# A change to a kernel

A Trainium2 kernel in raw Bass. Each change is traced through the code before it is run; then its result is given, and at the end why.

## The inputs

From the reference program:

~~~python
D_MODEL = 1024
BATCH = 1
SEQ = 1024
DEPTH = 1
MLA_HEADS = 8
QK_NOPE = 64
QK_ROPE = 32
V_HEAD = 64
Q_LORA = 256
KV_LORA = 128
ROPE_THETA = 10000.0
Q_BLOCK = 128
MLA_WIDTH = MLA_HEADS * V_HEAD
RWKV_HEADS = 8
RWKV_HEAD = 64
RWKV_WIDTH = RWKV_HEADS * RWKV_HEAD
DECAY_LORA = 64
A_LORA = 64
GATE_LORA = 128
GN_EPS = 64e-5
N_BRANCHES = 2
MIX_WIDTH = MLA_WIDTH + RWKV_WIDTH
FFN_HIDDEN = 2816
CONV_WIDTH = 3
NORM_EPS = 1e-6
MLA_COLS = Q_LORA + KV_LORA + QK_ROPE
RWKV_COLS = 3 * RWKV_WIDTH + A_LORA + 2 * DECAY_LORA + 2 * GATE_LORA
GATE_COLS = N_BRANCHES * D_MODEL
IN_COLS = MLA_COLS + RWKV_COLS + GATE_COLS
N_MIXERS = 4
D_FF = 4 * D_MODEL
RMS_EPS = 1e-6
CONV_KERNEL = 31
SHORT_CONV = 3
FOX_HEADS = 16
FOX_HEAD_DIM = D_MODEL // FOX_HEADS
GLA_HEADS = 4
GLA_DK = D_MODEL // 2
GLA_DV = D_MODEL
GLA_DK_HEAD = GLA_DK // GLA_HEADS
GLA_DV_HEAD = GLA_DV // GLA_HEADS
GLA_GATE_RANK = 16
GLA_TAU = 16.0
GLA_CHUNK = 64
_drawn_inputs = setup_inputs
def setup_inputs(seed=0):
    out = dict(first_inputs(seed))
    for name, value in second_inputs(seed + 1).items():
        if name != "x":
            out[name + "_2"] = value
    return out
def setup_inputs(seed=0):
    import zlib
    import numpy as np
    out = dict(_drawn_inputs(seed))
    spreads = {}
    factors = {'b_gate': 3.178,
     'q_a_norm_g': 8.0,
     'kv_a_norm_g': 8.0,
     'qn_norm_g': 8.0,
     'qr_norm_g': 8.0,
     'kn_norm_g': 8.0,
     'kr_norm_g': 8.0,
     'w2': 64.0,
     'a0': 14.144,
     'ln_x_b': 30.069,
     'ffn_conv_b': 19.98,
     'a_b_in_2': 67.212,
     'a_conv_b_2': 59.531,
     'a_ln_b_2': 86.914,
     'a_b_out_2': 60.801,
     'a2': 3.703,
     'k_k': 24.317,
     'k_a': 8.0,
     'r_k': 4.833,
     'ln_x_g': 8.0,
     'norm_ffn_g': 5.502,
     'mix_norm_2': 26.4,
     'mlp_norm_2': 3.738,
     'a_ln_g_2': 32.294}
    for name, (base, spread) in spreads.items():
        noise = np.random.default_rng([zlib.crc32(name.encode()), seed]).standard_normal(out[name].shape)
        drawn = base * np.exp(spread * noise) if base else spread * noise
        out[name] = __import__('jax').numpy.asarray(drawn.astype(out[name].dtype))
    for name, factor in factors.items():
        out[name] = (out[name] * factor).astype(out[name].dtype)
    return out
~~~

## The kernel

This version passes the check below. Parts that the changes do not touch are left out, as marked.

~~~python
import math
import numpy as np
import concourse.bass as bass
from concourse import mybir
F32 = mybir.dt.float32
F32R = mybir.dt.float32r
I32 = mybir.dt.int32
OP = mybir.AluOpType
AF = mybir.ActivationFunctionType
AX = mybir.AxisListType.X
S = 1024
KB = 1024
KAPPA = math.exp(-0.5)
VC = {}
def _vcols():
    at = 0
# ... lines 17 to 25 left out
CC = {}
def _ccols():
    at = 0
# ... lines 29 to 40 left out
    c[:, CC["id64"]:CC["id64"] + 64] = np.tile(np.eye(64), (2, 1))
# ... lines 42 to 75 left out
TILES = (0, 7, 1, 6, 2, 5, 3, 4)
ATT = 0.49
# ... lines 78 to 80 left out
    def up(self, *key):
        self.n += 1
        if self.fixed:
            assert self.value[key] == self.n, (self.sem.name, key)
        else:
            assert key not in self.value, (self.sem.name, key)
            self.value[key] = self.n
        return self.sem, 1
    def by(self, *key):
        return self.sem, self.value[key] if self.fixed else 1
# ... lines 91 to 94 left out
class Landings:
    def __init__(self, nc, name, n):
        self.sems, self.value, self.k, self.fixed = [nc.alloc_semaphore(f"{name}{i}") for i in range(n)], {}, 0, False
    def up(self, *key):
        i, self.k = self.k, self.k + 1
        at = (self.sems[i % len(self.sems)], 16 * (i // len(self.sems) + 1))
        if self.fixed:
            assert self.value[key][1] == at[1], key
        else:
            assert key not in self.value, key
            self.value[key] = at
        return at[0], 16
    def before(self):
        return [(self.sems[self.k % len(self.sems)], 16 * (self.k // len(self.sems)))] if self.k >= len(self.sems) else []
    def by(self, *key):
        return self.value[key] if self.fixed else (self.sems[0], 16)
# ... lines 111 to 119 left out
        self.aps, self.free, self.k, self.at = aps, [[] for _ in aps], 0, {}
    def take(self, key, *empties):
        i, self.k = self.k % len(self.aps), self.k + 1
        before, self.free[i], self.at[key] = self.free[i], list(empties), i
        return self.aps[i], [sig.by(*k) for sig, *k in before]
    def bank(self, *key):
        return self.aps[self.at.get(key, 0)]
# ... lines 127 to 129 left out
    def then_inc(self, sem, n):
        pass
    def wait_ge(self, sem, n):
        pass
# ... lines 134 to 137 left out
def build(nc, A, out):
    base = -(-nc.sbuf_base // 64) * 64
    def sb(name, kb, shape, dt=F32):
        return nc.alloc_sbuf_tensor_at(name, shape, dt, offset=base + int(kb * 1024))
# ... lines 142 to 155 left out
    ps = nc.alloc_psum_tensor("ps", [128, 4096], F32)
    bank = [ps[:, 512 * i:512 * (i + 1)] for i in range(8)]
# ... lines 158 to 167 left out
    def K(name, n, o=0):
        return cc[:, CC[name] + o:CC[name] + o + n]
    def vec(name, i=0, p0=0, p1=128):
        return vc[p0:p1, VC[name] + i:VC[name] + i + 1]
    ident, ones = K("ident", 128), K("ones", 128)
# ... lines 173 to 579 left out
        for m, src in enumerate((QN, KN)):
# ... lines 581 to 740 left out
    NF = 10
    rwf = dram("rwf", [8, 128, NF * 512])
# ... lines 743 to 745 left out
    t_pre, v_pre, a_pre, g_pre, d_f = signals("t_pre"), signals("v_pre"), signals("a_pre"), signals("g_pre"), landings("d_f", 8)
    LO = (("a", 0, 128, 0, 0), ("yf", 0, 128, 0, 4), ("yb", 0, 64, 1, 1), ("gf", 0, 128, 2, 2), ("gb", 0, 128, 3, 3))
    def row(name):
# ... lines 749 to 756 left out
    def pre_pe(e):
        empty = {"r": (a_pre, "r"), "k": (v_pre, "k"), "v": (a_pre, "v"), "a": (v_pre, "a0"), "yf": (v_pre, "w0f"),
# ... lines 759 to 827 left out
    def pre_pool(e):
        for n in range(8):
# ... lines 830 to 840 left out
            e.tensor_tensor(f[:, 5, :], w[:, 6, :], row("ln_b"), OP.add).then_inc(*g_pre.up(n, "bonus"))
            e.wait_ge(*g_pre.by(n, "bonus"))
            e.wait_ge(*a_pre.by(n, "wb"))
            e.dma_start(rwf[TILES[n]], f[:, :, :].rearrange("p f c -> p (f c)")).then_inc(*d_f.up(n))
# ... lines 845 to 849 left out
    L2 = [[sb(f"L2{d}{i}", ((164, 170), (148, 176))[d][i], [128, 3, 512]) for i in range(2)] for d in range(2)]
    wring = banks(bank[0:4])
    t_w, v_w, a_w, g_w = ([signals(f"{x}_w{d}") for d in range(2)] for x in "tvag")
    d_l, d_n, d_ob = ([landings(f"{x}{d}", n) for d in range(2)] for x, n in (("d_l", 4), ("d_n", 9), ("d_ob", 1)))
    d_lng = landings("d_lng", 1)
    v_ini = signals("v_ini")
    class Way:
        def __init__(x, d, kb, kx, ky, kz):
            x.sghi = sb(f"sghi{d}", kb + 0, [128, 512], F32R)
            x.sglo = sb(f"sglo{d}", kb + 2, [128, 512], F32R)
# ... lines 860 to 895 stand in the diff
            return ap.rearrange("p (g s b) -> p g s b", s=2, b=b_)[:, :, s, :]
        return ap.rearrange("p h (g s b) -> p h g s b", s=2, b=b_)[:, :, :, s, :]
    def packed(ap, lev):
        return ap[:, 0:256].rearrange("p (h g b) -> p h g b", h=8, b=1 << lev)
    def wfields(d, s):
# ... lines 901 to 917 stand in the diff
            e.wait_ge(*t_w[d].by(s - 1, "D"))
# ... lines 919 to 933 stand in the diff
            b1 = wtake(e, d, s, "cum1", (a, s, "E3"))
            b2 = wtake(e, d, s, "D", (a, s, "eD"))
            for n, ap in enumerate((b0, b1)):
                e.matmul(ap, trir[:, 2 * d + n, :], x.sghi[:, :], start=True, stop=False)
                m = e.matmul(ap, trir[:, 2 * d + n, :], x.sglo[:, :], start=False, stop=True)
            m.then_inc(*t.up(s, "cum"))
# ... lines 940 to 997 stand in the diff
                ap = wtake(e, d, s, "X4", (v, s, "X", 4))
                for i in range(8):
                    for cc_ in range(2):
                        m = e.matmul(ap[cols(cc_), 32 * i:32 * (i + 1)], x.XT[cols(cc_), i, :],
                                     part(Y[cols(cc_), i, :], lev, d), start=True, stop=True)
                m.then_inc(*t.up(s, "X4"))
            ap = wtake(e, d, s, ("XT", lev), (v, s, "XT", lev))
            for i in range(8):
                for cc_ in range(2):
# ... lines 1007 to 1133 stand in the diff
            if s:
                e.wait_ge(*d_n[d].by(s - 1, "st"))
# ... lines 1136 to 1156 stand in the diff
            e.wait_ge(*t.by(s, "Y", lev))
# ... lines 1158 to 1165 stand in the diff
                e.tensor_tensor(Xs, packed(wring.bank(d, s, "X4"), lev), Xs, OP.add).then_inc(*v.up(s, "X", 4))
# ... lines 1167 to 1237 stand in the diff
            e.tensor_tensor(x.Os[:, :], x.Os[:, :], lng[:, :], OP.mult).then_inc(*g.up(s, "Oln"))
            e.wait_ge(*g.by(s, "Oln"))
            e.wait_ge(*d_l[d].by(s, "v"))
            e.wait_ge(*d_l[d].by(s, "g"))
            e.tensor_tensor(x.Os[:, :], x.Os[:, :], bon, OP.add).then_inc(*g.up(s, "Ob"))
            e.wait_ge(*g.by(s, "Ob"))
            e.tensor_tensor(x.Os[:, :], x.Os[:, :], gd, OP.mult).then_inc(*g.up(s, "Og"))
            e.wait_ge(*g.by(s, "Og"))
# ... lines 1246 to 1254 stand in the diff
            e.wait_ge(*d_n[d].by(s, "st"))
            e.wait_ge(*t_w[d].by(s, "SC", 1))
# ... lines 1257 to 1262 stand in the diff
    Vh = [sb(f"Vh{i}", 32 + 2 * i, [128, 8, 64]) for i in range(2)]
    Oh = [sb(f"Oh{i}", 36 + 2 * i, [64, 512]) for i in range(2)]
    st_m = sb("st_m", 40, [128, 64])
# ... lines 1266 to 1274 left out
    def vh_sp(e, h):
        if h >= 2:
            e.wait_ge(*t_at.by("O", 8 * h - 9))
        e.dma_start(Vh[h % 2][:, :, :], vds[:, :, 64 * h:64 * (h + 1)]).then_inc(*d_vh.up(h))
    def pt_pe(e, u, half):
# ... lines 1280 to 1330 left out
    def att_act(e, u, c):
# ... lines 1332 to 1345 left out
        elif u and u % 2 == 0:
# ... lines 1347 to 1349 left out
            e.wait_ge(*t_at.by("O", w))
            if k >= 2 and g % 2 == 0:
                e.wait_ge(*d_oa.by(k - 2))
            e.activation(Oh[k % 2][:, 256 * (g % 2):256 * (g % 2) + 256], bank[7][0:64, 0:256], AF.Copy).then_inc(*a_at.up("O", w))
    def att_pool(e, u, c):
        if c == 1 and u and u % 4 == 0:
# ... lines 1356 to 1358 left out
            e.wait_ge(*a_at.by("O", w))
            e.dma_start(oas[h // 2, 64 * (h % 2):64 * (h % 2) + 64, 512 * (g // 2):512 * (g // 2) + 512],
                        Oh[k % 2][:, :]).then_inc(*d_oa.up(k))
    def att_sp(e, u, c):
        if c == 0 and u < 64 and u >= 8:
            h, j = u // 8, u % 8
            if j == 1 and h < 7:
# ... lines 1366 to 1393 stand in the diff
        e.wait_ge(*a_pre.all())
        e.wait_ge(*g_pre.all())
    def stored(e):
        for w in d_f.all():
            e.wait_ge(*w)
    def scan_pe(e):
        e.wait_ge(*v_pre.all())
        e.wait_ge(*a_pre.all())
        e.wait_ge(*v_ini.by("S", 1))
        scan(e, w_pe, att_pe)
    def scan_dve(e):
# ... lines 1405 to 1411 stand in the diff
        stored(e)
        scan(e, w_act, att_act)
# ... lines 1414 to 1416 left out
        scan(e, w_pool, att_pool)
    def scan_sp(e):
# ... lines 1419 to 1426 stand in the diff
            qk_sp(e, h)
            vh_sp(e, h)
        scan(e, w_sp, att_sp)
    def scan_over(e):
        for d in range(2):
            e.wait_ge(*t_w[d].all())
            e.wait_ge(*v_w[d].all())
            e.wait_ge(*a_w[d].all())
            e.wait_ge(*g_w[d].all())
            for w in d_ob[d].all():
# ... lines 1437 to 1534 left out
    def mix_pe(e):
# ... lines 1536 to 1546 left out
        for n in range(8):
# ... lines 1548 to 1550 left out
            W, c0_, c1_ = weights(p, 8), 128 * (n % 2), 128 * (n % 2) + 128
# ... lines 1552 to 1569 left out
        for (p, n0), key, empty in zip(names, tiles, empties):
# ... lines 1571 to 1605 left out
    def down_pe(e, p, t, v, b):
        panel_pe(e, p)
        W = weights(p, 2)
# ... lines 1609 to 1620 left out
    def ffn_pe(e):
        for blk in range(11):
            for k in range(2):
# ... lines 1624 to 1626 left out
                W = weights(p, 8)
# ... lines 1628 to 1698 left out
    Y = sb("Yc", 152, [128, 8, S])
# ... lines 1700 to 1705 left out
    NV_ = 31 - NPE
# ... lines 1707 to 1717 left out
    def conv_pe(e):
        for ch in range(8):
            p = PIX[f"ci{ch}"]
            panel_pe(e, p)
            W = weights(p, 8)
# ... lines 1723 to 1779 left out
    def conv_act(e):
        e.wait_ge(*v_h.by(2, "lo", 7))
        n = 0
        for ch in range(8):
# ... lines 1784 to 1787 left out
            if ch == 7:
                for k in range(NPE):
                    if k >= 2:
                        e.wait_ge(*t_cv.by("taps", 7, k - 2))
                    e.activation(dl[k % 2][:, :], ident, AF.Copy,
                                 scale=vec("a_conv_w", 31 * 7 + NV_ + k)).then_inc(*a_cv.up("dg", 7, k))
# ... lines 1794 to 1798 left out
            for q in range(1, NV_):
# ... lines 1800 to 1802 left out
                e.activation(pp[q % 2][:, :], u[:, CUT + q:S + q], AF.Copy,
                             scale=vec("a_conv_w", 31 * ch + q)).then_inc(*a_cv.up("tap", ch, q))
            panels_after(panel_act, e, PIX[f"ci{ch}"])
            if ch < 7:
                for k in range(NPE):
                    if ch:
                        e.wait_ge(*t_cv.by("taps", ch - 1, k))
                    e.activation(dg[k][:, :], ident, AF.Copy,
                                 scale=vec("a_conv_w", 31 * ch + NV_ + k)).then_inc(*a_cv.up("dg", ch, k))
# ... lines 1812 to 1843 left out
                e.tensor_tensor(Y[:, ch, :], Y[:, ch, :], mrs, OP.subtract).then_inc(*v_ln.up("Y", ch))
# ... lines 1845 to 1848 left out
            e.tensor_scalar(mrs[:, hs(h)], ring.bank("var", h), 1.0 / KB, 1e-6, OP.mult, OP.add).then_inc(*v_ln.up("var", h))
# ... lines 1850 to 1862 left out
            e.tensor_tensor(Y[:, ch, :], Y[:, ch, :], mrs, OP.subtract).then_inc(*g_ln.up("Y", ch))
# ... lines 1864 to 2089 left out
    def cols(name, i, v):
        V[:v.shape[0], VC[name] + i] = v
# ... lines 2092 to 2129 left out
    R = wi[:, 416:2400]
# ... lines 2131 to 2183 left out
~~~

## The check

Each version is built for the chip and then run in the instruction-level simulator with its race detector on. The run must end, and the outputs must be finite and agree with the reference within bounds. A version can fail by a data race, a semaphore race, a deadlock, NaN or inf, wrong values, a read of memory that it has not written, or a refusal by the build. The simulator fills memory that was never written with NaN and refuses most reads of bytes that still belong to an earlier tile.

## Change 1, to the kernel above

~~~diff
--- before.py
+++ after.py
@@ -860,36 +860,41 @@
             x.BT = sb(f"BT{d}", kb + 4, [128, 4, 128])
             x.KT = sb(f"KT{d}", kb + 6, [128, 4, 128])
             x.Dn = sb(f"Dn{d}", kb + 0, [128, 2048])
+            x.X = sb(f"X{d}", kb + 0, [128, 8, 64])
+            x.Y = sb(f"Y{d}", kb + 2, [128, 8, 64])
             x.E1 = sb(f"E1{d}", kb + 8, [128, 512])
             x.E2 = sb(f"E2{d}", kb + 10, [128, 512])
+            x.WU = sb(f"WU{d}", kb + 8, [128, 8, 2, 64])
             x.E3 = sb(f"E3{d}", kb + 12, [128, 512])
-            x.At = sb(f"At{d}", kb + 14, [128, 512])
-            x.Rt = sb(f"Rt{d}", kb + 16, [128, 512])
-            x.Bt = sb(f"Bt{d}", kb + 18, [128, 512])
-            x.Kt = sb(f"Kt{d}", kb + 20, [128, 512])
-            x.AR = sb(f"AR{d}", kb + 22, [128, 4, 2, 128])
-            x.SC = sb(f"SC{d}", kb + 26, [128, 8, 4, 64])
-            x.X = sb(f"X{d}", kx, [128, 8, 64])
-            x.XT = sb(f"XT{d}", kx + 2, [128, 8, 64])
-            x.Y = sb(f"Y{d}", kx + 4, [128, 8, 64])
-            x.WT = sb(f"WT{d}", kx + 6, [128, 2, 4, 64])
-            x.DMm = sb(f"DMm{d}", ky, [128, 2, 4, 128])
-            x.Sb = sb(f"Sb{d}", ky + 4, [128, 4, 128])
-            x.Os = sb(f"Os{d}", ky + 6, [128, 512])
+            x.SC = sb(f"SC{d}", kb + 14, [128, 4, 5, 2, 64])
+            x.AP = sb(f"AP{d}", kb + 24, [128, 4, 2, 128])
+            x.AR = sb(f"AR{d}", kb + 28, [128, 4, 2, 192])
+            x.Rt = sb(f"Rt{d}", kx, [128, 512])
+            x.Kt = sb(f"Kt{d}", kx + 2, [128, 512])
+            x.RG = sb(f"RG{d}", kx + 4, [128, 2, 4, 128])
+            x.XT = sb(f"XT{d}", ky, [128, 8, 64])
+            x.H = sb(f"H{d}", ky + 2, [128, 2, 4, 64])
+            x.Os = sb(f"Os{d}", ky + 4, [128, 512])
+            x.St = [sb(f"St{d}{i}", ky + 6 + i, [128, 4, 64]) for i in range(2)]
             x.sc = sb(f"sc{d}", kz, [128, 64])
             x.Nc = sb(f"Nc{d}", kz + 0.25, [128, 8, 16])
             x.Xc = sb(f"Xc{d}", kz + 0.75, [128, 8, 16])
             x.pr = sb(f"pr{d}", kz + 1.25, [128, 8, 16])
-            x.PVs = x.E2[:, :].rearrange("p (h c) -> p h c", h=8)
             x.Y2 = x.E3[:, :].rearrange("p (h c) -> p h c", h=8)
-            x.Us = x.E3
+            x.At = x.AP[:, :, 0, :]
+            x.Bt = x.SC[:, :, 4, :, :].rearrange("t p h c -> t p (h c)")
     D = [Way(0, 42, 76, 84, 92), Way(1, 93.75, 154, 186, 162)]
-    HH = [(e, p) for e in range(2) for p in range(4)]
-    NP_ = 16
+    HH = [(h, p) for p in range(4) for h in range(2)]
+    KA, KR, BA, BR = range(4)
+    ROWS_OF = {"row0": range(1, 6), "row1": range(6, 10), "row2": range(10, 13), "row3": range(13, 16)}
     def tile_of(d, s):
         return s if d == 0 else 7 - s
     def cols(n):
         return slice(64 * n, 64 * (n + 1))
+    def head(h, p):
+        return slice(128 * p + 64 * h, 128 * p + 64 * h + 64)
+    def pairs(x):
+        return x.rearrange("t (p c) -> t p c", p=4)
     def part(ap, lev, s):
         b_ = 1 << lev
         if len(ap.shape) == 2:
@@ -901,17 +906,9 @@
         r_, k_, kk, b_, sg = (L1[d][:, i, :] for i in range(5))
         v_, bon, gd = (L2[d][s % 2][:, i, :] for i in range(3))
         return r_, k_, kk, b_, sg, v_, bon, gd
-    def load_sp(e, d, s):
-        if s >= 8:
-            return
+    def load1_sp(e, d, s):
         j = tile_of(d, s)
-        if s >= 2:
-            e.wait_ge(*g_w[d].by(s - 2, "Og"))
-            e.wait_ge(*t_w[d].by(s - 2, "O", 1))
         e.wait_ge(*d_f.by(TILES.index(j)))
-        o = L2[d][s % 2]
-        e.dma_start(o[:, 0:2, :].rearrange("p f c -> p (f c)"), rwf[j][:, 4 * 512:6 * 512]).then_inc(*d_l[d].up(s, "v"))
-        e.dma_start(o[:, 2, :], rwf[j][:, (7 + 2 * d) * 512:(8 + 2 * d) * 512]).then_inc(*d_l[d].up(s, "g"))
         if s:
             e.wait_ge(*v_w[d].by(s - 1, "Bt"))
             e.wait_ge(*g_w[d].by(s - 1, "Kt"))
@@ -919,15 +916,24 @@
         o = L1[d]
         e.dma_start(o[:, 0:4, :].rearrange("p f c -> p (f c)"), rwf[j][:, 0:4 * 512]).then_inc(*d_l[d].up(s, "r"))
         e.dma_start(o[:, 4, :], rwf[j][:, (6 + 2 * d) * 512:(7 + 2 * d) * 512]).then_inc(*d_l[d].up(s, "sg"))
+    def load2_sp(e, d, s):
+        j = tile_of(d, s)
+        e.wait_ge(*d_f.by(TILES.index(j)))
+        if s >= 2:
+            e.wait_ge(*g_w[d].by(s - 2, "Og"))
+            e.wait_ge(*t_w[d].by(s - 2, "H"))
+        o = L2[d][s % 2]
+        e.dma_start(o[:, 0:2, :].rearrange("p f c -> p (f c)"), rwf[j][:, 4 * 512:6 * 512]).then_inc(*d_l[d].up(s, "v"))
+        e.dma_start(o[:, 2, :], rwf[j][:, (7 + 2 * d) * 512:(8 + 2 * d) * 512]).then_inc(*d_l[d].up(s, "g"))
     def wtake(e, d, s, name, *empties):
         ap, waits = wring.take((d, s, name), *empties)
         for w in waits:
             e.wait_ge(*w)
         return ap
     def w_pe(e, d, s, c):
-        x, t, v, a = D[d], t_w[d], v_w[d], a_w[d]
+        x, t, v, a, g = D[d], t_w[d], v_w[d], a_w[d], g_w[d]
         r_, k_, kk, b_, sg, v_, bon, gd = wfields(d, s)
-        if c == 1:
+        if c == "cum":
             e.wait_ge(*v.by(s, "sglo"))
             e.wait_ge(*d_l[d].by(s, "r"))
             b0 = wtake(e, d, s, "cum0", (a, s, "E2"))
@@ -940,58 +946,60 @@
             for p in range(4):
                 m = e.matmul(b2[:, 2 * p:2 * p + 2], sg[:, 128 * p:128 * (p + 1)], K("ones2", 2), start=True, stop=True)
             m.then_inc(*t.up(s, "D"))
-        if c == 2:
-            for n, (name, src, sig) in enumerate((("At", x.At, v), ("Bt", x.Bt, v), ("Rt", x.Rt, g_w[d]), ("Kt", x.Kt, g_w[d]))):
-                ap = wtake(e, d, s, name, (a, s, name + "T") if n % 2 == 0 else (v, s, name + "T"))
+        if c == "turn":
+            for name, sig, empty in (("At", v, a), ("Bt", v, v), ("Rt", g, a), ("Kt", g, v)):
+                ap = wtake(e, d, s, name, (empty, s, name + "T"))
                 e.wait_ge(*sig.by(s, name))
                 for p in range(4):
-                    m = e.transpose(ap[:, 128 * p:128 * (p + 1)], src[:, 128 * p:128 * (p + 1)], ident)
+                    src = {"At": x.AP[:, p, 0, :], "Bt": x.SC[:, p, 4, :, :].rearrange("t h c -> t (h c)"), "Rt": x.Rt[:, 128 * p:128 * (p + 1)],
+                           "Kt": x.Kt[:, 128 * p:128 * (p + 1)]}[name]
+                    m = e.transpose(ap[:, 128 * p:128 * (p + 1)], src, ident)
                 m.then_inc(*t.up(s, name))
-        if c == 3:
+        if c == "scores":
             e.wait_ge(*a.by(s, "RtT"))
             e.wait_ge(*v.by(s, "KtT"))
             for half in range(2):
-                bb = [wtake(e, d, s, ("SC", half, q), (v, s, "SC", half, q)) for q in range(2)]
-                for cc_ in range(2):
-                    for q in range(2):
-                        p = 2 * half + q
-                        for w, y in ((x.BT, 0), (x.KT, 128)):
+                bb = [wtake(e, d, s, ("SC", half, h), (v, s, "SC", half, h)) for h in range(2)]
+                for q in range(2):
+                    p = 2 * half + q
+                    for w, y in ((x.KT, 0), (x.BT, 128)):
+                        for cc_ in range(2):
                             for h in range(2):
                                 m = e.matmul(bb[h][cols(cc_), 256 * q + y:256 * q + y + 128], w[cols(h), p, cols(cc_)],
-                                             x.AR[cols(h), p, cc_, :], start=True, stop=True)
+                                             x.AR[cols(h), p, cc_, 0:128], start=True, stop=True)
                 m.then_inc(*t.up(s, "SC", half))
-        if c == 4:
+        if c == "PV":
             e.wait_ge(*v.by(s, "SC", 1, 1))
             ap = wtake(e, d, s, "PV", (a, s, "PV"))
             e.wait_ge(*d_l[d].by(s, "v"))
             e.wait_ge(*d_l[d].by(s, "g"))
-            for cc_ in range(2):
-                for i, (h, p) in enumerate(HH):
-                    m = e.matmul(ap[cols(cc_), 64 * i:64 * (i + 1)], x.SC[cols(cc_), i, 2, :],
-                                 v_[cols(cc_), 128 * p + 64 * h:128 * p + 64 * h + 64], start=True, stop=True)
+            for i, (h, p) in enumerate(HH):
+                for cc_ in range(2):
+                    m = e.matmul(ap[cols(cc_), 64 * i:64 * (i + 1)], x.SC[cols(cc_), p, KA, h, :], v_[cols(cc_), head(h, p)],
+                                 start=True, stop=True)
             m.then_inc(*t.up(s, "PV"))
-        if c == 7:
-            e.wait_ge(*g_w[d].by(s, "XT"))
+        if c == "X":
+            e.wait_ge(*g.by(s, "XT"))
             ap = wtake(e, d, s, "X", (a, s, "X"))
             for i in range(8):
                 for cc_ in range(2):
                     m = e.matmul(ap[cols(cc_), 64 * i:64 * (i + 1)], x.XT[cols(cc_), i, :], K("id64", 64)[cols(cc_), :],
                                  start=True, stop=True)
             m.then_inc(*t.up(s, "X"))
-        if c in (8, 10):
-            lev = 4 if c == 8 else 5
-            if c == 8:
+        if c in ("Y4", "Y5"):
+            lev = int(c[1])
+            if lev == 4:
                 e.wait_ge(*a.by(s, "X"))
             else:
                 e.wait_ge(*v.by(s, "XT", 4))
             ap = wtake(e, d, s, ("Y", lev), (v, s, "Y", lev))
-            for i in range(8):
+            for i, (h, p) in enumerate(HH):
                 for cc_ in range(2):
-                    m = e.matmul(ap[cols(cc_), 32 * i:32 * (i + 1)], x.SC[cols(cc_), i, 0, :],
+                    m = e.matmul(ap[cols(cc_), 32 * i:32 * (i + 1)], x.SC[cols(cc_), p, BA, h, :],
                                  part(x.X[cols(cc_), i, :], lev, d), start=True, stop=True)
             m.then_inc(*t.up(s, "Y", lev))
-        if c in (9, 11):
-            lev = 4 if c == 9 else 5
+        if c in ("X4", "X5"):
+            lev = int(c[1])
             Y = (x.Y, x.Y2)[lev % 2]
             e.wait_ge(*v.by(s, "Y", lev))
             if lev < 5:
@@ -1007,127 +1015,154 @@
                     m = e.matmul(ap[cols(cc_), 32 * i:32 * (i + 1)], Y[cols(cc_), i, :],
                                  part(x.XT[cols(cc_), i, :], lev, 1 - d), start=True, stop=True)
             m.then_inc(*t.up(s, "XT", lev))
-        if c == 12:
+        if c == "WU":
             e.wait_ge(*v.by(s, "XT", 5))
-            bb = [wtake(e, d, s, ("W", n), (a, s, "W", n)) for n in range(2)]
+            e.wait_ge(*a.by(s, "PV"))
+            bb = [wtake(e, d, s, ("WU", n), ((a, v)[n], s, "WU", n)) for n in range(2)]
+            for n in range(2):
+                for i in range(4):
+                    for cc_ in range(2):
+                        m = e.matmul(bb[n][cols(cc_), 128 * i:128 * (i + 1)], x.XT[cols(cc_), 4 * n + i, :],
+                                     x.AP[cols(cc_), 2 * n + i // 2, :, cols(i % 2)], start=True, stop=True)
+                m.then_inc(*t.up(s, "WU", n))
+        if c == "RG":
+            e.wait_ge(*a.by(s, "WU", 0))
+            e.wait_ge(*v.by(s, "WU", 1))
+            bb = [wtake(e, d, s, ("RG", n), (v, s, "RG", n)) for n in range(2)]
+            for p in range(4):
+                for h in range(2):
+                    for cc_ in range(2):
+                        m = e.matmul(bb[cc_][cols(h), 128 * p:128 * (p + 1)], x.WU[cols(cc_), 2 * p + h, 0, :],
+                                     x.SC[cols(cc_), p, BR:BR + 2, h, :], start=True, stop=True)
+            m.then_inc(*t.up(s, "RG"))
+        if c == "OH":
+            Ob = wtake(e, d, s, "Oi", (a, s, "Oi"))
+            Hb = [wtake(e, d, s, ("H", n), (a, s, "H", n)) for n in range(2)]
             for i, (h, p) in enumerate(HH):
                 for cc_ in range(2):
-                    m = e.matmul(bb[cc_][cols(h), 64 * p:64 * (p + 1)], x.At[cols(cc_), 128 * p + 64 * h:128 * p + 64 * h + 64],
-                                 x.XT[cols(cc_), i, :], start=True, stop=True)
-            m.then_inc(*t.up(s, "W"))
-        if c in (13, 14):
-            n = c - 13
+                    e.matmul(Ob[cols(cc_), head(h, p)], x.SC[cols(cc_), p, KR, h, :], v_[cols(cc_), head(h, p)],
+                             start=i == 0, stop=False, skip_group_check=True)
+            for p in range(4):
+                for cc_ in range(2):
+                    for h in range(2):
+                        e.matmul(Hb[cc_][cols(h), 64 * p:64 * (p + 1)], x.Kt[cols(cc_), head(h, p)],
+                                 v_[cols(cc_), head(h, p)], start=p == 0, stop=False, skip_group_check=True)
+            for i, (h, p) in enumerate(HH):
+                for cc_ in range(2):
+                    m = e.matmul(Ob[cols(cc_), head(h, p)], x.SC[cols(cc_), p, BR, h, :], x.WU[cols(cc_), i, 1, :],
+                                 start=False, stop=i == 7, skip_group_check=True)
+            m.then_inc(*t.up(s, "Oi"))
+            for p in range(4):
+                for cc_ in range(2):
+                    for h in range(2):
+                        m = e.matmul(Hb[cc_][cols(h), 64 * p:64 * (p + 1)], x.SC[cols(cc_), p, 4, h, :],
+                                     x.WU[cols(cc_), 2 * p + h, 1, :], start=False, stop=p == 3, skip_group_check=True)
+            m.then_inc(*t.up(s, "H"))
+        if c in ("S0", "S1"):
+            n = int(c[1])
             cc_ = n if d == 0 else 1 - n
-            q = cols(cc_)
             if n == 0:
-                e.wait_ge(*a.by(s, "PV"))
-                e.wait_ge(*a.by(s, "W", 1))
-            ap = wtake(e, d, s, ("U", n), (v, s, "U", n))
-            for i, (h, p) in enumerate(HH):
-                e.matmul(ap[q, 128 * p + 64 * h:128 * p + 64 * h + 64], x.XT[q, i, :], x.PVs[q, i, :], start=i == 0,
-                         stop=False, skip_group_check=True)
+                e.wait_ge(*v.by(s, "RG", 1))
             if s or n:
-                e.wait_ge(*(v.by(s, "S", n - 1) if n else v.by(s - 1, "S", 1)))
+                e.wait_ge(*(v.by(s, "S", 0) if n else v.by(s - 1, "S", 1)))
             else:
                 e.wait_ge(*v_ini.by("S", d))
-            for p in range(4):
-                m = e.matmul(ap[q, 128 * p:128 * (p + 1)], x.WT[:, cc_, p, :], x.Sb[:, p, :], start=False, stop=p == 3,
-                             skip_group_check=True)
-            m.then_inc(*t.up(s, "U", n))
-            Ob = wtake(e, d, s, ("O", n), (a, s, "O", n))
-            for p in range(4):
-                m = e.matmul(Ob[q, 128 * p:128 * (p + 1)], x.AR[:, p, cc_, 64:128], x.Sb[:, p, :], start=p == 0, stop=False,
-                             skip_group_check=True)
-            m.then_inc(*t.up(s, "R", n))
-            for i, (h, p) in enumerate(HH):
-                f = slice(128 * p + 64 * h, 128 * p + 64 * h + 64)
-                e.matmul(Ob[q, f], x.SC[q, i, 3, :], v_[q, f], start=False, stop=False, skip_group_check=True)
             ap = wtake(e, d, s, ("S", n), (v, s, "S+", n))
             for p in range(4):
-                f = slice(128 * p, 128 * (p + 1))
-                e.matmul(ap[:, f], x.Kt[q, f], v_[q, f], start=p == 0, stop=False, skip_group_check=True)
-            e.wait_ge(*v.by(s, "U", n))
+                for h in range(2):
+                    m = e.matmul(ap[cols(h), 64 * p:64 * (p + 1)], x.RG[cols(h), cc_, p, 64:128], x.St[n][cols(h), p, :],
+                                 start=True, stop=True)
+            m.then_inc(*t.up(s, "S", n))
+            Ob = [wtake(e, d, s, ("O", n, h), (v, s, "O", n, h)) for h in range(2)]
             for p in range(4):
-                f = slice(128 * p, 128 * (p + 1))
-                m = e.matmul(ap[:, f], x.Bt[q, f], x.Us[q, f], start=False, stop=p == 3, skip_group_check=True)
-            m.then_inc(*t.up(s, "S", n))
-            for i, (h, p) in enumerate(HH):
-                f = slice(128 * p + 64 * h, 128 * p + 64 * h + 64)
-                m = e.matmul(Ob[q, f], x.SC[q, i, 1, :], x.Us[q, f], start=False, stop=i == 7, skip_group_check=True)
+                for h in range(2):
+                    m = e.matmul(Ob[h][cols(cc_), 64 * p:64 * (p + 1)], x.RG[cols(h), cc_, p, 0:64], x.St[n][cols(h), p, :],
+                                 start=True, stop=True)
             m.then_inc(*t.up(s, "O", n))
     def w_act(e, d, s, c):
         x, t, a = D[d], t_w[d], a_w[d]
         r_, k_, kk, b_, sg, v_, bon, gd = wfields(d, s)
-        if c == 0:
+        if c == "split":
             e.wait_ge(*d_l[d].by(s, "r"))
             e.wait_ge(*d_l[d].by(s, "sg"))
             if s:
-                e.wait_ge(*v_w[d].by(s - 1, "row", 15))
+                e.wait_ge(*t.by(s - 1, "Y", 5))
             e.activation(x.sghi[:, :], sg, AF.Copy).then_inc(*a.up(s, "sghi"))
-        if c == 1:
+        if c == "cum":
             e.wait_ge(*t.by(s, "cum"))
             if s:
-                e.wait_ge(*v_w[d].by(s - 1, "var"))
-                e.wait_ge(*g_w[d].by(s - 1, "DM", 1))
-                e.wait_ge(*t.by(s - 1, "O", 1))
+                e.wait_ge(*t.by(s - 1, "H"))
             e.activation(x.E1[:, :], wring.bank(d, s, "cum0"), AF.Exp, scale=-KAPPA).then_inc(*a.up(s, "E1"))
             e.activation(x.E2[:, :], wring.bank(d, s, "cum0"), AF.Exp, scale=KAPPA).then_inc(*a.up(s, "E2"))
             e.activation(x.E3[:, :], wring.bank(d, s, "cum1"), AF.Exp, scale=-KAPPA).then_inc(*a.up(s, "E3"))
             e.wait_ge(*t.by(s, "D"))
-            e.activation(x.sc[:, 0:8], wring.bank(d, s, "D")[:, 0:8], AF.Exp, scale=-KAPPA).then_inc(*a.up(s, "eD"))
-        if c == 2:
+            if s >= 2:
+                e.wait_ge(*v_w[d].by(s - 2, "S", 1))
+            e.activation(x.sc[:, 8 * (s % 2):8 * (s % 2) + 8], wring.bank(d, s, "D")[:, 0:8], AF.Exp,
+                         scale=-KAPPA).then_inc(*a.up(s, "eD"))
+        if c == "turn":
             for n, name in ((0, "At"), (1, "Rt")):
                 e.wait_ge(*t.by(s, name))
-                if s and n == 0:
-                    e.wait_ge(*t.by(s - 1, "O", 1))
+                if s and n == 1:
+                    e.wait_ge(*v_w[d].by(s - 1, "RG", 1))
                 e.activation(x.AR[:, :, :, 64 * n:64 * n + 64],
                              wring.bank(d, s, name).rearrange("q (p c t) -> q p c t", p=4, c=2),
                              AF.Copy).then_inc(*a.up(s, name + "T"))
-        if c == 4:
+        if c == "PV":
             e.wait_ge(*t.by(s, "PV"))
-            e.wait_ge(*g_w[d].by(s, "Kt"))
-            e.activation(x.PVs[:, :, :].rearrange("p h c -> p (h c)"), wring.bank(d, s, "PV"), AF.Copy).then_inc(*a.up(s, "PV"))
-        if c == 7:
+            e.activation(x.AP[:, :, 1, :], pairs(wring.bank(d, s, "PV")),
+                         AF.Copy).then_inc(*a.up(s, "PV"))
+        if c == "X":
             e.wait_ge(*t.by(s, "X"))
             e.activation(x.X[:, :, :].rearrange("p h t -> p (h t)"), wring.bank(d, s, "X"), AF.Copy).then_inc(*a.up(s, "X"))
-        if c == 12:
-            e.wait_ge(*t.by(s, "W"))
+        if c == "WU":
+            e.wait_ge(*t.by(s, "WU", 0))
+            e.wait_ge(*(v_w[d].by(s - 1, "sum2") if s else v_w[d].by(s, "Nc0")))
+            e.activation(x.WU[:, 0:4, :, :].rearrange("p h m c -> p (h m c)"), wring.bank(d, s, ("WU", 0)),
+                         AF.Copy).then_inc(*a.up(s, "WU", 0))
+        if c == "OH":
+            e.wait_ge(*t.by(s, "Oi"))
+            if s:
+                e.wait_ge(*d_ob[d].by(s - 1))
+            e.activation(x.Os[:, :], wring.bank(d, s, "Oi"), AF.Copy).then_inc(*a.up(s, "Oi"))
+            e.wait_ge(*t.by(s, "H"))
+            if s:
+                e.wait_ge(*v_w[d].by(s - 1, "S+", 1))
             for n in range(2):
-                e.activation(x.WT[:, n, :, :].rearrange("q p t -> q (p t)"), wring.bank(d, s, ("W", n))[:, 0:256],
-                             AF.Copy).then_inc(*a.up(s, "W", n))
-        if c in (13, 14):
-            n = c - 13
-            q = cols(n if d == 0 else 1 - n)
-            e.wait_ge(*t.by(s, "O", n))
-            if s and n == 0:
-                e.wait_ge(*d_ob[d].by(s - 1))
-            e.activation(x.Os[q, :], wring.bank(d, s, ("O", n))[q, :], AF.Copy).then_inc(*a.up(s, "O", n))
-        if c == 15:
+                e.activation(x.H[:, n, :, :].rearrange("p q c -> p (q c)"), wring.bank(d, s, ("H", n))[:, 0:256],
+                             AF.Copy).then_inc(*a.up(s, "H", n))
+        if c == "post1":
             e.wait_ge(*v_w[d].by(s, "O-mu"))
+            e.wait_ge(*(v_w[d].by(s + 1, "Nc0") if s < 7 else t.by(s, "H")))
             e.activation(x.E1[:, :], x.Os[:, :], AF.Square).then_inc(*a.up(s, "O2"))
     def w_dve(e, d, s, c):
         x, t, v, a, g = D[d], t_w[d], v_w[d], a_w[d], g_w[d]
         r_, k_, kk, b_, sg, v_, bon, gd = wfields(d, s)
         sc = x.sc
-        if c == 0:
+        if c == "split":
             e.wait_ge(*a.by(s, "sghi"))
             e.tensor_tensor(x.sglo[:, :], sg, x.sghi[:, :].bitcast(F32), OP.subtract).then_inc(*v.up(s, "sglo"))
-        if c == 2:
+        if c == "mul":
             e.wait_ge(*a.by(s, "E3"))
-            e.scalar_tensor_tensor(out=x.At[:, :], in0=kk, scalar=-1.0, in1=x.E3[:, :], op0=OP.mult,
+            e.scalar_tensor_tensor(out=x.At, in0=pairs(kk), scalar=-1.0, in1=pairs(x.E3[:, :]), op0=OP.mult,
                                    op1=OP.mult).then_inc(*v.up(s, "At"))
-            e.tensor_tensor(x.Bt[:, :], b_, x.E2[:, :], OP.mult).then_inc(*v.up(s, "Bt"))
+            if s:
+                e.wait_ge(*t.by(s - 1, "H"))
+            e.tensor_tensor(x.Bt, pairs(b_), pairs(x.E2[:, :]), OP.mult).then_inc(*v.up(s, "Bt"))
+        if c == "turn":
             for name, dst in (("Bt", x.BT), ("Kt", x.KT)):
                 e.wait_ge(*t.by(s, name))
                 e.tensor_copy(dst[:, :, :].rearrange("q p t -> q (p t)"), wring.bank(d, s, name)).then_inc(*v.up(s, name + "T"))
-        if c == 3:
+        if c == "scores":
             for half in range(2):
                 e.wait_ge(*t.by(s, "SC", half))
                 for h in range(2):
-                    e.tensor_tensor(x.SC[:, 4 * h + 2 * half:4 * h + 2 * half + 2, :, :].rearrange("p h m t -> p h (m t)"),
-                                    wring.bank(d, s, ("SC", half, h)).rearrange("p (h m) -> p h m", h=2),
-                                    K("smask", 256, 256 * d)[:, None, :].broadcast_to([128, 2, 256]),
+                    e.tensor_tensor(x.SC[:, 2 * half:2 * half + 2, 0:4, h, :],
+                                    wring.bank(d, s, ("SC", half, h)).rearrange("p (q m t) -> p q m t", q=2, m=4),
+                                    K("smask", 256, 256 * d).rearrange("p (m t) -> p m t", m=4)[:, None, :, :]
+                                    .broadcast_to([128, 2, 4, 64]),
                                     OP.mult).then_inc(*v.up(s, "SC", half, h))
+        if c == "Nc":
             e1v = x.E1[:, :].rearrange("p (h t) -> p h t", h=8)
             id16 = K("id16", 16)[:, None, :].broadcast_to([128, 8, 16])
             e.wait_ge(*g.by(s, "bm"))
@@ -1136,21 +1171,23 @@
             e.tensor_reduce(x.Nc[:, :, :], e1v.rearrange("p h (b t) -> p h t b", b=4), AX, OP.add).then_inc(*v.up(s, "Nc0"))
             e.wait_ge(*v.by(s, "Nc0"))
             e.tensor_tensor(x.Nc[:, :, :], x.Nc[:, :, :], id16, OP.add).then_inc(*v.up(s, "Nc"))
+            if s:
+                e.wait_ge(*g.by(s - 1, "XT"))
             e.tensor_copy(x.Xc[:, :, :], id16).then_inc(*v.up(s, "Xc"))
-        if c in (5, 6):
+        if c in ROWS_OF:
             Dv = x.Dn[:, :].rearrange("p (u h t) -> p h u t", u=16, h=8)
-            if c == 5:
+            if c == "row0":
                 for q in range(8):
                     e.wait_ge(*d_n[d].by(s, q))
                 e.wait_ge(*v.by(s, "Xc"))
-            for n in range(1, 9) if c == 5 else range(9, 16):
+            for n in ROWS_OF[c]:
                 y, u = (n, slice(0, n + 1)) if d == 0 else (15 - n, slice(15 - n, 16))
                 e.tensor_tensor(x.pr[:, :, 0:n + 1], x.Xc[:, :, u], Dv[:, :, u, y], OP.mult).then_inc(*v.up(s, "prod", n))
                 e.wait_ge(*v.by(s, "prod", n))
                 e.tensor_reduce(x.Xc[:, :, y:y + 1], x.pr[:, :, 0:n + 1], AX, OP.add).then_inc(*v.up(s, "row", n))
                 e.wait_ge(*v.by(s, "row", n))
-        if c in (8, 10):
-            lev = 4 if c == 8 else 5
+        if c in ("Y4", "Y5"):
+            lev = int(c[1])
             Y = (x.Y, x.Y2)[lev % 2]
             m = part(K("lmask", 64, 64 * (2 * d + lev - 4)), lev, d)
             m = m[:, None, :, :].broadcast_to([128, 8, 32 >> lev, 1 << lev])
@@ -1158,8 +1195,8 @@
             e.wait_ge(*g.by(s, "Y0", lev))
             e.tensor_tensor(part(Y[:, :, :], lev, d), packed(wring.bank(d, s, ("Y", lev)), lev), m,
                             OP.mult).then_inc(*v.up(s, "Y", lev))
-        if c in (9, 11):
-            lev = 4 if c == 9 else 5
+        if c in ("X4", "X5"):
+            lev = int(c[1])
             if lev < 5:
                 Xs = part(x.X[:, :, :], lev, d)
                 e.wait_ge(*t.by(s, "X4"))
@@ -1167,71 +1204,75 @@
             Xs = part(x.XT[:, :, :], lev, 1 - d)
             e.wait_ge(*t.by(s, "XT", lev))
             e.tensor_tensor(Xs, packed(wring.bank(d, s, ("XT", lev)), lev), Xs, OP.add).then_inc(*v.up(s, "XT", lev))
-        if c in (13, 14):
-            n = c - 13
+        if c == "WU":
+            e.wait_ge(*t.by(s, "WU", 1))
+            e.wait_ge(*g.by(s, "Kt"))
+            e.tensor_copy(x.WU[:, 4:8, :, :].rearrange("p h m c -> p (h m c)"),
+                          wring.bank(d, s, ("WU", 1))).then_inc(*v.up(s, "WU", 1))
+        if c == "RG":
+            e.wait_ge(*t.by(s, "RG"))
+            for n in range(2):
+                e.tensor_tensor(x.RG[:, n, :, :], wring.bank(d, s, ("RG", n)).rearrange("q (p t) -> q p t", p=4),
+                                x.AR[:, :, n, 64:192], OP.add).then_inc(*v.up(s, "RG", n))
+        if c in ("S0", "S1"):
+            n = int(c[1])
             cc_ = n if d == 0 else 1 - n
             q = cols(cc_)
-            e.wait_ge(*t.by(s, "U", n))
-            e.tensor_copy(x.Us[q, :], wring.bank(d, s, ("U", n))[q, :]).then_inc(*v.up(s, "U", n))
+            dm = sc[:, 8 * (s % 2):8 * (s % 2) + 8].rearrange("p (q c) -> p q c", q=4)[:, :, cc_:cc_ + 1]
             e.wait_ge(*t.by(s, "S", n))
-            e.tensor_tensor(x.Sb[:, :, :], wring.bank(d, s, ("S", n)).rearrange("q (p c) -> q p c", p=4), x.Sb[:, :, :],
-                            OP.add).then_inc(*v.up(s, "S+", n))
+            e.wait_ge(*a.by(s, "H", 1))
+            e.tensor_tensor(x.St[1 - n][:, :, :], wring.bank(d, s, ("S", n))[:, 0:256].rearrange("q (p c) -> q p c", p=4),
+                            x.H[:, cc_, :, :], OP.add).then_inc(*v.up(s, "S+", n))
             e.wait_ge(*v.by(s, "S+", n))
-            if n == 0:
-                e.wait_ge(*g.by(s, "DM", 1))
-            e.tensor_tensor(x.Sb[:, :, :], x.Sb[:, :, :], x.DMm[:, cc_, :, :], OP.mult).then_inc(*v.up(s, "S", n))
-        if c == 15:
-            e.wait_ge(*a.by(s, "O", 1))
+            e.tensor_tensor(x.St[1 - n][:, :, :], x.St[1 - n][:, :, :], dm.broadcast_to([128, 4, 64]),
+                            OP.mult).then_inc(*v.up(s, "S", n))
+            e.wait_ge(*t.by(s, "O", n))
+            Ov = x.Os[:, :].rearrange("t (p h c) -> t p h c", p=4, h=2)
+            for h in range(2):
+                e.tensor_tensor(Ov[q, :, h, :], wring.bank(d, s, ("O", n, h))[q, 0:256].rearrange("t (p c) -> t p c", p=4),
+                                Ov[q, :, h, :], OP.add).then_inc(*v.up(s, "O", n, h))
+        if c == "post1":
+            e.wait_ge(*v.by(s, "O", 1, 1))
             e.tensor_reduce(sc[:, 16:24], heads(x.Os[:, :]), AX, OP.add).then_inc(*v.up(s, "sum"))
             e.wait_ge(*v.by(s, "sum"))
             e.tensor_scalar(sc[:, 16:24], sc[:, 16:24], 1.0 / 64, None, OP.mult).then_inc(*v.up(s, "mu"))
             e.wait_ge(*v.by(s, "mu"))
             e.tensor_tensor(heads(x.Os[:, :]), heads(x.Os[:, :]), over(sc[:, 16:24]), OP.subtract).then_inc(*v.up(s, "O-mu"))
+        if c == "post2":
             e.wait_ge(*a.by(s, "O2"))
             e.tensor_reduce(sc[:, 24:32], heads(x.E1[:, :]), AX, OP.add).then_inc(*v.up(s, "sum2"))
             e.wait_ge(*v.by(s, "sum2"))
             e.tensor_scalar(sc[:, 24:32], sc[:, 24:32], 1.0 / 64, 64e-5, OP.mult, OP.add).then_inc(*v.up(s, "var"))
-        if c == 16:
+        if c == "post3":
             e.wait_ge(*g.by(s, "rstd"))
             e.tensor_tensor(heads(x.Os[:, :]), heads(x.Os[:, :]), over(sc[:, 32:40]), OP.mult).then_inc(*v.up(s, "On"))
     def w_pool(e, d, s, c):
         x, t, v, a, g = D[d], t_w[d], v_w[d], a_w[d], g_w[d]
         r_, k_, kk, b_, sg, v_, bon, gd = wfields(d, s)
-        if c == 2:
+        if c == "mul":
             e.wait_ge(*a.by(s, "E2"))
             e.tensor_tensor(x.Rt[:, :], r_, x.E1[:, :], OP.mult).then_inc(*g.up(s, "Rt"))
             e.tensor_tensor(x.Kt[:, :], k_, x.E2[:, :], OP.mult).then_inc(*g.up(s, "Kt"))
-            e.wait_ge(*a.by(s, "eD"))
-            if s:
-                e.wait_ge(*v.by(s - 1, "S", 1))
-            dm = x.sc[:, 0:8].rearrange("p (q c) -> p q c", q=4)
-            for n in range(2):
-                e.tensor_tensor(x.DMm[:, n, :, :], K("bd", 128)[:, None, :].broadcast_to([128, 4, 128]),
-                                dm[:, :, n:n + 1].broadcast_to([128, 4, 128]), OP.mult).then_inc(*g.up(s, "DM", n))
-        if c == 3:
+        if c == "PV":
             e.wait_ge(*v.by(s, "SC", 1, 1))
             e.wait_ge(*g.by(s, "Rt"))
-            e.tensor_tensor(x.E1[:, :].rearrange("p (h t) -> p h t", h=8), x.SC[:, :, 0, :],
-                            K("bm", 64)[:, None, :].broadcast_to([128, 8, 64]), OP.mult).then_inc(*g.up(s, "bm"))
-        if c == 6:
+            e.tensor_tensor(x.E1[:, :].rearrange("t (p h c) -> t p h c", p=4, h=2), x.SC[:, :, BA, :, :],
+                            K("bm", 64)[:, None, None, :].broadcast_to([128, 4, 2, 64]), OP.mult).then_inc(*g.up(s, "bm"))
+        if c == "spread":
             e.wait_ge(*v.by(s, "row", 15))
             if s:
-                e.wait_ge(*t.by(s - 1, "O", 1))
+                e.wait_ge(*t.by(s - 1, "WU", 1))
             e.tensor_tensor(x.XT[:, :, :].rearrange("p h (b t) -> p h b t", b=4),
                             x.Xc[:, :, None, :].broadcast_to([128, 8, 4, 16]),
                             K("bm", 64).rearrange("p (b t) -> p b t", b=4)[:, None, :, :].broadcast_to([128, 8, 4, 16]),
                             OP.mult).then_inc(*g.up(s, "XT"))
-        if c in (8, 10):
-            lev = 4 if c == 8 else 5
-            if lev == 4 and s:
-                e.wait_ge(*t.by(s - 1, "XT", 4))
-            if lev == 5:
-                e.wait_ge(*v.by(s, "At"))
-            e.memset((x.Y, x.Y2)[lev % 2][:, :, :], 0.0).then_inc(*g.up(s, "Y0", lev))
-        if c == 15:
+            e.memset(x.Y[:, :, :], 0.0).then_inc(*g.up(s, "Y0", 4))
+            e.wait_ge(*v.by(s, "At"))
+            e.memset(x.Y2[:, :, :], 0.0).then_inc(*g.up(s, "Y0", 5))
+        if c == "post2":
             e.wait_ge(*v.by(s, "var"))
             e.tensor_tensor(x.sc[:, 32:40], x.sc[:, 24:32], K("mhalf", 8), OP.pow).then_inc(*g.up(s, "rstd"))
-        if c == 16:
+        if c == "post3":
             e.wait_ge(*v.by(s, "On"))
             if s == 0:
                 e.wait_ge(*d_lng.by())
@@ -1246,9 +1287,9 @@
             e.dma_start(obs[d, tile_of(d, s)], x.Os[:, :]).then_inc(*d_ob[d].up(s))
     def w_sp(e, d, s, c):
         x = D[d]
-        if c == 2:
-            load_sp(e, d, s + 1)
-        if c == 3:
+        if c == "turn" and s < 7:
+            load1_sp(e, d, s + 1)
+        if c == "Nc":
             nb = nbs[d, s % 2]
             e.wait_ge(*v_w[d].by(s, "Nc"))
             e.dma_start(nb, x.Nc[:, :, :].rearrange("p h t -> p (h t)")).then_inc(*d_n[d].up(s, "st"))
@@ -1257,6 +1298,8 @@
             for q in range(8):
                 e.dma_start(x.Dn[16 * q:16 * (q + 1), :], nb[16 * q:16 * (q + 1), :].rearrange("u f -> (u f)")[None, :]
                             .broadcast_to([16, 2048])).then_inc(*d_n[d].up(s, q))
+        if c == "row3" and s < 7:
+            load2_sp(e, d, s + 1)
     qk = [sb(f"qk{i}", 8 * i, [96, 2, S]) for i in range(2)]
     Pb = [sb(f"Pb{i}", 16 + 4 * i, [128, S]) for i in range(2)]
     PT = sb("PT", 24, [128, 8, 256])
@@ -1366,28 +1409,37 @@
                 qk_sp(e, h + 1)
             if j == 3 and h < 7:
                 vh_sp(e, h + 1)
+    BEFORE = ("split", "cum", "mul", "turn", "scores", "PV", "Nc")
+    BETWEEN = ("S0", "S1", "post1", "row0", "post2", "row1", "post3", "row2", "row3")
+    AFTER = ("spread", "X", "Y4", "X4", "Y5", "X5", "WU", "RG", "OH")
+    LATER, UNITS = 12, 130
+    def way_calls():
+        made = []
+        for s in range(9):
+            for c in BEFORE + BETWEEN + AFTER:
+                late = c in ("S0", "S1", "post1", "post2", "post3")
+                if late and s:
+                    made.append((s - 1, c))
+                if not late and s < 8:
+                    made.append((s, c))
+        return made
     def slots():
-        made, credit, at = [], 0.0, 0
-        for call in range(8 * NP_ + 1):
+        calls = way_calls()
+        n, made, at = len(calls) + LATER, [], 0
+        for k in range(n):
             for d in range(2):
-                made.append((d, call))
-                credit += ATT
-                while credit >= 1:
-                    credit -= 1
-                    made.append((2, at))
-                    at += 1
-        return made + [(2, i) for i in range(at, 130)]
+                if 0 <= k - LATER * d < len(calls):
+                    made.append((d, *calls[k - LATER * d]))
+            while at < UNITS * (k + 1) // n:
+                made.append((2, at // 2, at % 2))
+                at += 1
+        return made
     def scan(e, w_, a_):
-        for who, call in slots():
+        for who, s, c in slots():
             if who == 2:
-                if call < 130:
-                    a_(e, call // 2, call % 2)
+                a_(e, s, c)
             else:
-                s, c = divmod(call, NP_)
-                if c == 0 and s:
-                    w_(e, who, s - 1, NP_)
-                if s < 8:
-                    w_(e, who, s, c)
+                w_(e, who, s, c)
     def pre_over(e):
         e.wait_ge(*t_pre.all())
         e.wait_ge(*v_pre.all())
@@ -1405,7 +1457,8 @@
         pre_over(e)
         stored(e)
         for d in range(2):
-            e.memset(D[d].Sb[:, :, :], 0.0).then_inc(*v_ini.up("S", d))
+            e.tensor_copy(D[d].AR[:, :, :, 128:192], K("id64", 64)[:, None, None, :].broadcast_to([128, 4, 2, 64]))
+            e.memset(D[d].St[0][:, :, :], 0.0).then_inc(*v_ini.up("S", d))
         scan(e, w_dve, att_dve)
     def scan_act(e):
         pre_over(e)
@@ -1419,8 +1472,9 @@
         e.wait_ge(*g_pre.all())
         e.wait_ge(*t_pre.all())
         e.dma_start(lng[:, :], A["rows"][6:7, :].broadcast_to([128, 512])).then_inc(*d_lng.up())
-        load_sp(e, 0, 0)
-        load_sp(e, 1, 0)
+        for d in range(2):
+            load2_sp(e, d, 0)
+            load1_sp(e, d, 0)
         pre_over(e)
         stored(e)
         for h in range(2):
~~~

### Trace

1. The hunks in order.
- `Way`: X and Y move onto kb+0..4 (over sghi, sglo, Dn); WU lies over E1/E2; SC gains a fifth slot holding Bt; AP holds At and PV; AR widens to 192; RG, H, St are new; `HH` becomes pair-major.
- `load_sp` splits into `load1_sp` (L1) and `load2_sp` (L2); `d_l` order changes.
- `w_pe`: named stages; new WU, RG, OH, S0/S1, all on `wring` (banks 0 to 3).
- `w_act`, `w_dve`, `w_pool`: new waits, `sc` halves by `s % 2`, Y memsets move to "spread".
- `w_sp`: loads at "turn" and "row3".
- `slots`: way 1 runs 12 calls later.
- `scan_dve`: identity into AR, memset of St[0]; `scan_sp`: initial loads.

2. Space. Way 0: kb 42, AR (4·2·192·4 B = 6 KiB) ends at 42+34 = 76 = kx; RG ends at 84 = ky; St[1] ends at 92 = kz. Way 1: 93.75 to 127.75 (as before), kx 154 to 162 = kz, ky 186 to 194. The footprints are unchanged.

3. Call order. `way_calls` gives 20 calls for s = 0 (no late stages), 25 for s = 1..7, 5 for s = 8: 200. "Nc" of s precedes post1 of s−1, so ACT's wait on `(s + 1, "Nc0")` points backwards. ACT "WU" waits `(s - 1, "sum2")`, issued earlier. For s = 7 post1 waits `t.by(7, "H")`. `made.append((2, at // 2, at % 2))` gives the same (u, c) as before. No forward wait appears.

4. `d_l` has 4 semaphores. Start: v, g, r, sg on semaphores 0..3 at 16. Each later round issues r, sg, then v, g: r(1) on semaphore 0 at 32, sg(1) on 1, v(1) on 2, g(1) on 3. Can r(1) overlap v(0) on semaphore 0? It is issued at "turn" of s = 0, and the waits on v(0) come only at "PV". SP passes `stored(e)` before the scan, but that waits on `d_f`. `load1_sp` waits `v.by(0,"Bt")`, `g.by(0,"Kt")`, `t.by(0,"D")`; these follow the landings of r(0) (semaphore 2) and sg(0) (semaphore 3). None of these waits is on v(0) or g(0) itself.

5. Following that up. PE at "PV" of s = 0 runs `e.wait_ge(*d_l[d].by(s, "v"))`: semaphore 0 ≥ 16. The first increments on semaphore 0 are v(0) and r(1). r(1) depends on "mul" of s = 0, which precedes PE's "turn" and "scores", so r(1) can be in flight before PE reaches that wait. The Trainium skill, "DMA: Bandwidth & Descriptors", states that HWDGE completion is not FIFO per issuing engine and that two in-flight DMAs on one semaphore can fill the count with the later one's early completions. So if r(1) could be issued before v(0) had landed, the value 16 could be met by parts of both DMAs. The same condition holds for semaphore 1 with g(0) and sg(1).

6. Did the old order have this overlap? There each round was v, g, r, sg on fixed semaphores. v(1) went out at c == 2 of s = 0 with no wait but the one on `d_f` (`if s >= 2` false), and PE waited v(0) at c == 4. So the passing version also placed a second increment on semaphore 0 with nothing ordering it after v(0). That does not prove safety. It shows the same shape of overlap, on the same semaphore, same queue, both 128 partitions, ran through the check. In time, v(0) is issued before `pre_over` and `stored`, long before r(1). Step 5 stands as possible, not certain. For s ≥ 1: r(s+1) follows r(s) through Bt(s). v(1) on semaphore 2 follows r(0) in practice, since SP's r(1) wait came first; v(s+1) at "row3" follows SP's `v.by(s,"Nc")`, behind bm(s), not behind PE's "PV" wait. For s ≥ 1, `g.by(s-1,"Og")` covers v(s−1) only; v(s) shares the semaphore. SP also waits `t.by(s, "SC", 1)`, which precedes "PV". The same unordered pair remains, as it did before.

7. Region kb+0..8. sghi(s+1) waits `t.by(s,"Y",5)`, the last PE read of X; PE's reads of Y (X4, XT4) precede it in matmul order. The DVE add into X ("X",4) precedes XT4, which Y5 waits for. sglo follows sghi. Dn landing follows SC(s) on SP. Pool's `memset(x.Y)` follows `row 15`, the last Dn read. ACT's X copy follows `g.by(s,"XT")` through PE. BT(s+1) follows the transposes after cum(s+1). This region closes.

8. Does the X matmul of Y5 read a finished X? It waits `v.by(s,"XT",4)`, a later DVE increment than ("X",4); that pairing is unchanged.

9. E1/E2/WU. E1, E2 (s+1) wait `t.by(s,"H")`, the last PE reader of WU. Pool's bm writes E1 after Rt; DVE Nc0 reads it; O2(s−1) overwrites after Nc0(s); WU 0 waits sum2(s−1). WU 1 covers E2: it waits `g.by(s,"Kt")`, and Bt was retired through SC. E3(s+1) over Y2(s): XT5 precedes H on PE. Y2 memset waits At.

10. AP. At(s+1) waits E3(s+1), behind H(s), behind WU(s) matmuls. PV(s+1) follows on PE. SC slots 0..3 (s+1) follow H(s) on PE; Bt waits H(s−1). Rt/Kt wait E2, behind H(s−1).

11. AR identity. The `tensor_copy` has no increment. Its reader is DVE "RG", many DVE-completion waits later; the memset after it increments `v_ini`. AtT(s+1) into 0:64: readers are scores(s), ordered on PE. RtT waits RG 1. The scores wait RtT, later on ACT than AtT.

12. RG(s+1) follows S/O(s) on PE. H(s+1) waits S+ (s,1). St[1−n] write: readers S(n−1), O(n−1) precede S(n) on PE. Os: Oi waits `d_ob(s-1)`; DVE's add waits `a.by(s,"H",1)`, after Oi on ACT. eD waits S(s−2,1); dm reads follow H 1. XT(s) waits WU 1 (s−1); Xc waits g XT.

13. PSUM row tiles. The Trainium skill, "PSUM — Partial Sum Buffer", forbids two row tiles on one bank and quadrant at once. S: row h, output partitions h. RG, WU, PV, H, Oi: bank or output half follows the row. O: bank per h. OH: first `start` per bank and half, others overwrite cleared columns, then accumulate; three takes in a ring of four, no other take inside the call. Each take's empty signal exists. ("O",n,h) and "S+" are DVE reads of distinct banks. cum0 is emptied by E2, after E1.

14. Values. Scores give K·A, K·R, B·A, B·R, matching KA, KR, BA, BR. Before, the order was BA, BR, KA, KR under the same `smask`, whose lines are left out; masks alternate A, R in both. RG = Wᵀ[BR | Bt] + [Rᵀ | I]; S' = (S + BtᵀWS + H)·d; O = Oi + (R + BRᵀW)S. These equal the old recurrences. WU index 4n+i equals 2p+h with p = 2n + i//2.

15. Operands: DVE's score writes to SC use four dims, one PSUM input each; Pool touches only SBUF; SBUF input pairs start at equal partitions.

16. Forecast. No certain fault was found. The riskiest new access is ACT's Square into E1 between Nc0 and WU, closed by `v_w[d].by(s + 1, "Nc0")` and `(s - 1, "sum2")`. The `d_l` semaphore sharing of step 5 is the possible fault. A pass is forecast.

Verdict before the run: it passes the check (chance of passing: 62 in 100).

### Result

The version passed the check. It also gave the right result on a Trainium2 chip.

## Why change 1 passed

A near version failed with a data race:

~~~text
PsumBankConflict: PSUM bank conflict (core 0): DVE READ(ps) and the earlier PE WRITE(ps) both use PSUM bank 1, partitions 0-31, and nothing orders them: the earlier instruction is PE instruction #2955 and engine DVE is only synchronized with PE instructions through #2948.
Prior Instruction I-3636 :  PE Matmult out=[dt.float32@ps_set+960:[[4096, 64], [1, 64]]] in=[dt.float32@St00_133_set+192:[[256, 64], [1, 64]], dt.float32@RG0_129_set+384:[[1024, 64], [1, 64]]] start_tensor_calc=True stop_tensor_calc=True tile_size=(64, 64) tile_position=(0, 0) 
[cut]
~~~

From that version to this one:

~~~diff
--- before.py
+++ after.py
@@ -1068,5 +1068,5 @@
             else:
                 e.wait_ge(*v_ini.by("S", d))
-            ap = wtake(e, d, s, ("S", n), (v, s, "O", n, 0))
+            ap = wtake(e, d, s, ("S", n), (v, s, "S+", n))
             for p in range(4):
                 for h in range(2):
@@ -1074,9 +1074,9 @@
                                  start=True, stop=True)
             m.then_inc(*t.up(s, "S", n))
-            other = wtake(e, d, s, ("O", n), (v, s, "O", n, 1))
+            Ob = [wtake(e, d, s, ("O", n, h), (v, s, "O", n, h)) for h in range(2)]
             for p in range(4):
                 for h in range(2):
-                    o = ap[cols(cc_), 256 + 64 * p:256 + 64 * (p + 1)] if h == cc_ else other[cols(cc_), 64 * p:64 * (p + 1)]
-                    m = e.matmul(o, x.RG[cols(h), cc_, p, 0:64], x.St[n][cols(h), p, :], start=True, stop=True)
+                    m = e.matmul(Ob[h][cols(cc_), 64 * p:64 * (p + 1)], x.RG[cols(h), cc_, p, 0:64], x.St[n][cols(h), p, :],
+                                 start=True, stop=True)
             m.then_inc(*t.up(s, "O", n))
     def w_act(e, d, s, c):
@@ -1229,8 +1229,7 @@
             e.wait_ge(*t.by(s, "O", n))
             Ov = x.Os[:, :].rearrange("t (p h c) -> t p h c", p=4, h=2)
-            for k, (h, o) in enumerate(((cc_, wring.bank(d, s, ("S", n))[:, 256:512]),
-                                        (1 - cc_, wring.bank(d, s, ("O", n))[:, 0:256]))):
-                e.tensor_tensor(Ov[q, :, h, :], o[q, :].rearrange("t (p c) -> t p c", p=4), Ov[q, :, h, :],
-                                OP.add).then_inc(*v.up(s, "O", n, k))
+            for h in range(2):
+                e.tensor_tensor(Ov[q, :, h, :], wring.bank(d, s, ("O", n, h))[q, 0:256].rearrange("t (p c) -> t p c", p=4),
+                                Ov[q, :, h, :], OP.add).then_inc(*v.up(s, "O", n, h))
         if c == "post1":
             e.wait_ge(*v.by(s, "O", 1, 1))
~~~

The tightest place is the PSUM use of stages "S0" and "S1". The rule comes from the Trainium skill, "PSUM — Partial Sum Buffer": two engines on one bank and quadrant collide even on disjoint columns, so ordering goes by bank, not by address.

The near version wrote the `h == cc_` half of O into `ap[cols(cc_), 256 + 64 * p:256 + 64 * (p + 1)]`, the bank that holds S. The DVE add for "S+" reads columns 0:256 of that bank with nothing later on PE waited for than `e.wait_ge(*t.by(s, "S", n))`, so the O matmuls that follow can write it meanwhile.

The message fits. The write at `ps_set+960` is 512 + 448: bank 1, column 256 + 64·3, so p = 3. Its operand `RG0_129_set+384` is `RG[cols(0), 0, 3, 0:64]` (3·128), tile (0, 0): d = 0, n = 0, h = 0. From #2948 to #2955 is 7 instructions, the place of (p = 3, h = 0) among the O matmuls. The reader is cut off; the "S+" add is the only printed DVE read of that bank that waits for nothing later on PE than `t.by(s, "S", n)`.

The passing line is `Ob = [wtake(e, d, s, ("O", n, h), (v, s, "O", n, h)) for h in range(2)]`. S and the two O halves take three distinct banks of four. Nothing writes the S bank after its increment until `(v, s, "S+", n)` frees it.

The trace in hindsight. The forecast was right. Step 13 decided it: "O: bank per h", with ("O",n,h) and "S+" read from distinct banks. Step 6 is false for s ≥ 1: `g.by(s-1,"Og")` does not cover v(s−1) only. It follows `t.by(s-1,"O",1)`, and PE issues "S0" and "S1" of s−1 after its waits on v(s) and g(s) at "PV" of s, so v(s+1) and g(s+1) go out after v(s) and g(s) have landed. Step 16 ranked the Square into E1 as riskiest; the near version's run points to the S bank. Of the `d_l` overlap of steps 4 to 6, only v(0) with r(1) and g(0) with sg(1) have no wait of their own in the passing version. No semaphore race was reported and the chip run was right; whether the pair can cross under other timing was not run. Step 6 leaned on the earlier version having the same overlap. Step 14 rested on the left-out `smask` lines; the agreement with the reference settles it.

To carry over. When a change packs a second matmul result into the free columns of a PSUM bank, check that every reader of that bank waits for the last PE write to the same bank and quadrant, not only for the write to its own columns, or that the later PE write waits for the reader.
